# A change to a kernel

A Trainium2 kernel in Tile. Each change is traced through the code before it is run; then its result is given, and at the end why.

## The inputs

From the reference program:

~~~python
D_MODEL = 1024
BATCH = 1
SEQ = 1024
DEPTH = 2
GRID_W = 64
CTX_LEN = 256
HEAD_DIM = 64
SWA_HEADS = 6
SWA_KV_HEADS = 2
WINDOW = 128
GLB_HEADS = 6
GLB_KV_HEADS = 2
MLA_HEADS = 4
MLA_NOPE_DIM = 64
MLA_ROPE_DIM = 32
MLA_V_DIM = 64
MLA_Q_RANK = 256
MLA_KV_RANK = 128
MIX_WIDTH = (SWA_HEADS + GLB_HEADS) * HEAD_DIM + MLA_HEADS * MLA_V_DIM
BLOCK = 128
ROPE_THETA = 10000.0
N_EXPERTS = 16
N_GROUPS = 4
EXPERTS_PER_GROUP = N_EXPERTS // N_GROUPS
TOPK_GROUPS = 1
GROUP_SCORE_TOPK = 2
TOP_K = 2
D_EXPERT = 512
D_SHARED = 512
MOE_BLOCK = 128
EPS = 1e-6
NEG_INF = -1e30
IN_SPLIT_SIZES = (SWA_HEADS * HEAD_DIM, SWA_KV_HEADS * HEAD_DIM, SWA_KV_HEADS * HEAD_DIM,
                  GLB_HEADS * HEAD_DIM, GLB_KV_HEADS * HEAD_DIM, GLB_KV_HEADS * HEAD_DIM,
                  MLA_Q_RANK, MLA_KV_RANK, MLA_ROPE_DIM)
IN_WIDTH = sum(IN_SPLIT_SIZES)
IN_SPLIT_POINTS = tuple(int(p) for p in np.cumsum(IN_SPLIT_SIZES)[:-1])
_drawn_inputs = setup_inputs
def setup_inputs(seed: int = 0) -> dict:
    key = jax.random.key(seed)
    ks = jax.random.split(key, 26)
    L, D, E = DEPTH, D_MODEL, N_EXPERTS
    def nrm(k, shape, s):
        return jax.random.normal(k, shape, jnp.float32) * s
    return {
        "x": nrm(ks[0], (BATCH, SEQ, D), 1.0),
        "c": nrm(ks[1], (BATCH, D), 1.0),
        "ctx": nrm(ks[2], (BATCH, CTX_LEN, D), 1.0),
        "c_ctx": nrm(ks[3], (D,), 1.0),
        "w_mod": nrm(ks[4], (L, D, 6 * D), 0.5 * D ** -0.5),
        "b_mod": nrm(ks[5], (L, 6 * D), 0.02),
        "norm_mix_g": 1.0 + nrm(ks[6], (L, D), 0.1),
        "norm_ffn_g": 1.0 + nrm(ks[7], (L, D), 0.1),
        "w_in": nrm(ks[8], (L, D, IN_WIDTH), D ** -0.5),
        "w_out": nrm(ks[9], (L, MIX_WIDTH, D), MIX_WIDTH ** -0.5),
        "swa_sink": nrm(ks[10], (L, SWA_HEADS), 0.5),
        "glb_q_gain": 1.0 + nrm(ks[11], (L, HEAD_DIM), 0.1),
        "glb_k_gain": 1.0 + nrm(ks[12], (L, HEAD_DIM), 0.1),
        "mla_q_gain": 1.0 + nrm(ks[13], (L, MLA_Q_RANK), 0.1),
        "mla_w_uq": nrm(ks[14], (L, MLA_Q_RANK, MLA_HEADS * (MLA_NOPE_DIM + MLA_ROPE_DIM)), MLA_Q_RANK ** -0.5),
        "mla_kv_gain": 1.0 + nrm(ks[15], (L, MLA_KV_RANK), 0.1),
        "mla_w_ukv": nrm(ks[16], (L, MLA_KV_RANK, MLA_HEADS * (MLA_NOPE_DIM + MLA_V_DIM)), MLA_KV_RANK ** -0.5),
        "router_w": nrm(ks[17], (D, E), D ** -0.5),
        "router_bias": nrm(ks[18], (E,), 0.01),
        "exp_w_gate": nrm(ks[19], (L, E, D, D_EXPERT), D ** -0.5),
        "exp_w_up": nrm(ks[20], (L, E, D, D_EXPERT), D ** -0.5),
        "exp_w_down": nrm(ks[21], (L, E, D_EXPERT, D), D_EXPERT ** -0.5),
        "shr_w_gate": nrm(ks[22], (L, D, D_SHARED), D ** -0.5),
        "shr_w_up": nrm(ks[23], (L, D, D_SHARED), D ** -0.5),
        "shr_w_down": nrm(ks[24], (L, D_SHARED, D), D_SHARED ** -0.5),
        "final_norm_g": 1.0 + nrm(ks[25], (D,), 0.1),
    }
def setup_inputs(seed=0):
    import zlib
    import numpy as np
    out = dict(_drawn_inputs(seed))
    spreads = {}
    factors = {'swa_sink': 8.0, 'glb_q_gain': 5.028, 'glb_k_gain': 6.778, 'mla_q_gain': 4.125}
    for name, (base, spread) in spreads.items():
        noise = np.random.default_rng([zlib.crc32(name.encode()), seed]).standard_normal(out[name].shape)
        drawn = base * np.exp(spread * noise) if base else spread * noise
        out[name] = __import__('jax').numpy.asarray(drawn.astype(out[name].dtype))
    for name, factor in factors.items():
        out[name] = (out[name] * factor).astype(out[name].dtype)
    return out
~~~

## The kernel

This version passes the check below. Parts that the changes do not touch are left out, as marked.

~~~python
from contextlib import ExitStack
import numpy as np
import concourse.bass as bass
import concourse.tile as tile
from concourse import mybir
F32 = mybir.dt.float32
F32R = mybir.dt.float32r
BF16 = mybir.dt.bfloat16
I32 = mybir.dt.int32
AF = mybir.ActivationFunctionType
OP = mybir.AluOpType
AX = mybir.AxisListType
# ... lines 13 to 15 left out
P = 128
D = 1024
KD = D // P
DEPTH = 2
NB = 10
NCB = 2
T = NB * P
CTX = NCB * P
E = 16
# ... lines 25 to 28 left out
GRP = ((0, 448), (448, 896), (896, 1280), (1280, 1696))
# ... lines 30 to 38 left out
WO_AT = (2, 5, 8, 11, 14, 17, 20, 23)
_CONST = (("ident", 128), ("rot", 1536), ("mask", 640),
          ("tok", NB), ("iota", E), ("key16", E), ("key4", 4), ("lev", 8), ("blk", OVF + 1), ("none", 256), ("tri", 128), ("sel", 2))
# ... lines 42 to 46 left out
def host_consts():
# ... lines 48 to 51 left out
    sel = np.zeros((128, 2))
    for j in range(4):
        sel[32 * j, 0] = 1.0
        sel[32 * j + 1, 1] = 1.0
    c["sel"] = sel
# ... lines 57 to 68 left out
    rot = []
    for d in (64, 32):
# ... lines 71 to 79 left out
        rot += [cc.reshape(128, 8, d), ss.reshape(128, 8, d)]
    c["rot"] = np.concatenate(rot, axis=2)
    return np.ascontiguousarray(
        np.concatenate([np.asarray(c[n], np.float32).reshape(128, w) for n, w in _CONST], axis=1))
class Net:
    def __init__(self, tc, I, out, dbg=None):
        self.tc, self.nc, self.I, self.out, self.dbg = tc, tc.nc, I, out, dbg or {}
        self.es = ExitStack()
    def pool(self, es, name, bufs=1, space=None, **kw):
# ... lines 89 to 92 left out
        return es.enter_context(self.tc.tile_pool(name=name, bufs=bufs, **kw))
    def t(self, pool, tag, shape, dt=F32, bufs=None):
        kw = {} if bufs is None else {"bufs": bufs}
        return pool.tile(list(shape), dt, name=tag, tag=tag, **kw)
# ... lines 97 to 111 left out
    def const(self, pool, first, last, q=None):
        a, b = COFF[first][0], COFF[last][1]
        t = self.t(pool, "c_" + first, [P, b - a])
        (q or self.nc.sync).dma_start(t[:], self.I["consts"][:, a:b])
        for n, (x, y) in COFF.items():
            if a <= x and y <= b:
                self.c[n] = t[:, x - a:y - a]
        return t
    def setup(self):
        nc, I = self.nc, self.I
        es = self.es
        self.cp = self.pool(es, "consts")
        self.dr = self.pool(es, "scratch", space=DRAM)
        self.rtp = self.pool(es, "rtp")
        self.sc = self.t(self.rtp, "sc", [P, NB, E])
        cp = self.cp
        self.c = {}
        self.const(cp, "ident", "ident")
        self.early = ExitStack()
        ep = self.pool(self.early, "early")
        tes = ExitStack()
        tp = self.pool(tes, "once")
        c2 = self.const(tp, "tri", "sel")
# ... lines 135 to 143 stand in the diff
        self.oneb = self.t(cp, "oneb", [P, P], BF16)
        nc.vector.memset(self.oneb[:], 1.0)
        self.scT = self.t(ep, "scT", [P, KD, 32])
        nc.vector.memset(self.scT[:], 0.0)
        craw = self.t(tp, "craw", [P, 2, KD])
        nc.scalar.dma_start(craw[:, 0], I["c"].rearrange("o (k p) -> p (o k)", p=P))
        nc.scalar.dma_start(craw[:, 1], I["c_ctx"].rearrange("(k p) -> p k", p=P))
        nc.scalar.activation(self.scT[:, :, 0], craw[:, 0], AF.Silu)
        nc.scalar.activation(self.scT[:, :, 1], craw[:, 1], AF.Silu)
        self.rw = self.t(cp, "rw", [P, KD, 32], F32R)
        rraw = self.t(tp, "rraw", [P, KD, E])
        nc.scalar.dma_start(rraw[:], I["router_w"].rearrange("(k p) e -> p k e", p=P))
        self.split(self.rw[:, :, 0:E], self.rw[:, :, E:2 * E], rraw[:])
        tes.close()
        self.rb = self.t(cp, "rb", [P, E])
        nc.scalar.dma_start(self.rb[:], I["router_bias"].partition_broadcast(P))
        self.mod = [[self.dr.tile([2, D], F32, name=f"mod{l}_{s}", tag=f"mod{l}_{s}") for s in range(6)]
                    for l in range(DEPTH)]
        d = lambda n, s, dt=F32: self.dr.tile(s, dt, name=n, tag=n)
        self.h2 = d("h2", [T + P, D])
        self.S = []
        for l in range(DEPTH):
            self.S.append(dict(
                q=d(f"q{l}", [2, 6, P, T]), k=d(f"k{l}", [2, 2, P, T]),
                v=d(f"v{l}", [8, P, NB, P]), mq=d(f"mq{l}", [2, 4, 96, T]), mk=d(f"mk{l}", [2, 4, 96, T]),
                x=[d(f"x{l}_{b}", [P, D], F32) for b in range(NB)],
                h2=self.h2, f=d(f"f{l}", [T + P, D]), tok=d(f"tok{l}", [NSLOT, 2], F32)))
    def mod_steps(self, pool, ps, l, c0, wtile, q):
        nc, I = self.nc, self.I
        W = MW
        st = {}
# ... lines 175 to 184 left out
        def second():
            m2, hl = ps("m2"), st["hl"]
            nc.tensor.matmul(m2[0:2, 0:W], self.sel[:], hl[:, 0], start=True, stop=False)
            nc.tensor.matmul(m2[0:2, 0:W], self.sel[:], hl[:, 1], start=False, stop=True)
            row = self.t(pool, "mrow", [2, 2, W], bufs=2)
            q.dma_start(row[:, 0], I["b_mod"][l, c0:c0 + W].partition_broadcast(2))
            seg, at = divmod(c0, D)
            if seg in (1, 4):
                g = I["norm_mix_g" if seg == 1 else "norm_ffn_g"][l, at:at + W]
# ... lines 194 to 197 left out
            q.dma_start(self.mod[l][seg][:, at:at + W], row[:, 0])
        return load, first, second
    def first_mods(self, pool, hp, ps, st, w_load, w_split):
        nc, I = self.nc, self.I
        W, n = MW, D // MW
        A, B = st["A"], st["B"] = self.t(hp, "A", [P, D]), self.t(hp, "B", [P, D])
        selb = self.t(pool, "selb", [P, 2, P], F32R)
        nc.scalar.copy(selb[:], self.sel[:].bitcast(F32)[:, :, None].to_broadcast([P, 2, P]))
        todo = [(seg, i * W) for seg in (1, 0) for i in range(n)]
        brow = self.t(pool, "brow", [34, D])
        nc.scalar.dma_start(brow[0:2], I["b_mod"][0, D:2 * D].partition_broadcast(2))
        nc.scalar.dma_start(brow[32:34], I["b_mod"][0, 0:D].partition_broadcast(2))
        grow = self.t(pool, "grow", [P, D])
        nc.scalar.dma_start(grow[:], I["norm_mix_g"][0].partition_broadcast(P))
        ld = []
        def load():
# ... lines 214 to 216 left out
            seg, at = todo[len(ld)]
            c0 = seg * D + at
# ... lines 219 to 233 left out
        for i, (seg, at) in enumerate(todo):
            r = slice(0, 2) if seg else slice(32, 34)
            nc.vector.tensor_tensor(m[r, 0:W], m[r, 0:W], brow[r, at:at + W], op=OP.add)
# ... lines 237 to 244 left out
            if at == 0:
                mt = self.t(hp, "Rr", [P, 16, 64], bufs=2)[:].rearrange("p n d -> p (n d)")
            for s, dst in ((1, A if seg else B), (0, mt)):
                dst, o = dst[:, at:at + W], m2[:, s * W:(s + 1) * W]
                if seg:
                    nc.vector.scalar_tensor_tensor(dst, o, 1.0, grow[:, at:at + W], op0=OP.add, op1=OP.mult)
                else:
                    nc.scalar.copy(dst, o)
            if at + W == D:
                nc.gpsimd.dma_start(self.mod[0][seg][0:1, :], mt[0:1, :])
            if i == 6:
                w_split(0)
    def mrow(self, pool, tag, l, seg, s, bufs=1):
        t = self.t(pool, tag, [P, D], bufs=bufs)
        self.nc.scalar.dma_start(t[:], self.mod[l][seg][s, :].partition_broadcast(P))
        return t
    def norm_r(self, pool, x, h):
        ss = self.t(pool, "ss", [P, 1], bufs=2)
        self.nc.scalar.activation(h[:], x, AF.Square, accum_out=ss[:])
        return self.rinv(pool, ss[:], D)
    def norm_mod(self, x, r, A, B, h):
        nc = self.nc
        nc.vector.scalar_tensor_tensor(h[:], x, r[:], A, op0=OP.mult, op1=OP.mult)
        nc.vector.tensor_tensor(h[:], h[:], B, op=OP.add)
    def transp8(self, hT, h, ps):
        nc = self.nc
        for g in range(2):
            tp = ps(self, "tp", [P, 4, P])
            for j in range(4):
# ... lines 274 to 287 stand in the diff
        pool = self.pool(self.pre_es, "pre", side="right")
        last = l == DEPTH - 1
        rows = {"gate": self.mod[l][5][0 if last else 1, :]}
        if last:
            rows["fg"] = self.I["final_norm_g"]
        else:
            rows["A"], rows["B"] = (self.mod[l + 1][seg][1, :] for seg in (1, 0))
        for b in (NCB, NCB + 1) if last else (0,):
            t = self.pre[b] = self.t(pool, f"x{b}", [P, D])
            nc.sync.dma_start(t[:], self.S[l]["x"][b])
        for n, r in rows.items():
            t = self.pre[n] = self.t(pool, n, [P, D])
            nc.sync.dma_start(t[:], r.partition_broadcast(P))
    def rope(self, out, src, C, Sg, tmp, n, nf):
        nc = self.nc
        d = 4 * nf
        cb = C.rearrange("p (o d) -> p o d", o=1).to_broadcast([P, n, d])
        s5 = src.rearrange("p n (h a f) -> p n h a f", h=2, a=2)
        t5 = tmp.rearrange("p n (h a f) -> p n h a f", h=2, a=2)
        g5 = Sg.rearrange("p (o h a f) -> p o h a f", o=1, h=2, a=2)
        for a in range(2):
            nc.vector.tensor_tensor(t5[:, :, :, a], s5[:, :, :, 1 - a],
                                    g5[:, :, :, a].to_broadcast([P, n, 2, nf]), op=OP.mult)
        nc.vector.tensor_tensor(out, src, cb, op=OP.mult)
        nc.vector.tensor_tensor(out, out, tmp, op=OP.add)
    def qkv(self, l):
        es = ExitStack()
        with es:
            self.projections(l, es)
    def projections(self, l, es):
        nc, I, tc = self.nc, self.I, self.tc
        S = self.S[l]
        pp = self.pool(es, "qkvp", space=PSUM)
        PSB = {"tp": 2, "qkv": 4, "aux": 2}
        ps = lambda s, tag, shape: s.t(pp, tag, shape, bufs=PSB[tag])
        wp = self.pool(es, "qkvw")
        rp = self.pool(es, "qkvr")
        hp = self.pool(es, "qkvh")
# ... lines 326 to 339 stand in the diff
                t = slot(i, F32)
                g, kh = divmod(i, 2)
                a, b = GRP[g]
                nc.sync.dma_start(view(t, i), I["w_in"][l, kh * 512:(kh + 1) * 512, a:b].rearrange(
                    "(k p) n -> p k n", p=P))
            else:
                t = [self.t(hp, "VS", [P, 1024], bufs=2)[:, 0:768], self.t(hp, "sT", [P, 1024], bufs=2)[:, 0:512]]
                nc.sync.dma_start(t[0].rearrange("p (k n) -> p k n", k=2),
                                  I["mla_w_uq"][l].rearrange("(k p) n -> p k n", p=P))
                nc.sync.dma_start(t[1], I["mla_w_ukv"][l])
            raw.append(t)
        def w_split(n):
            while len(split) < min(n + 1, NW):
                i = len(split)
                split.append(i)
                w = 4 * (GRP[i // 2][1] - GRP[i // 2][0]) if i < 8 else 1280
                hi = self.t(wq if i else wp, f"wh{i}", [P, w], F32R)
                lo = slot((i - 1) % 9, F32R)
                wh[i], wl[i] = view(hi, i), view(lo, i)
                if i < 8:
                    self.split(wh[i], wl[i], view(raw[i], i))
                else:
                    for t, a, b in zip(raw[i], (0, 768), (768, 1280)):
                        self.split(wh[i][:, a:b], wl[i][:, a:b], t)
        def mla_w():
            return [(t[:, 0:768].rearrange("p (k n) -> p k n", k=2), t[:, 768:1280]) for t in (wh[8], wl[8])]
        if l == 0:
            mes = ExitStack()
            with mes, tc.manual_schedule(engines={ET.PE, ET.Activation, ET.DVE, ET.Pool}):
                self.first_mods(self.pool(mes, "modw0"), hp, psm, st, w_load, w_split)
        wq = self.pool(es, "qkvx")
        def fetch(b):
            lat = b >= NCB
            s = 0 if lat else 1
            if l and b == 0:
                st.update(self.pre)
            if b == NCB:
                if l:
                    st["gate"] = self.mrow(hp, "gate", l - 1, 5, s)
                st["A"] = self.mrow(hp, "A", l, 1, s)
                st["B"] = self.mrow(hp, "B", l, 0, s)
            if l == 0:
                x = self.t(hp, "x", [P, D], bufs=1)
# ... lines 383 to 390 stand in the diff
        nc.scalar.dma_start(gq[:, 0], I["glb_q_gain"][l].partition_broadcast(P))
        nc.scalar.dma_start(gq[:, 1], I["glb_k_gain"][l].partition_broadcast(P))
        nc.vector.tensor_scalar(gq[:, 0], gq[:, 0], 0.125, None, op0=OP.mult)
        gm = self.t(hp, "gm", [P, 384])
        nc.scalar.dma_start(gm[:, 0:256], I["mla_q_gain"][l].partition_broadcast(P))
        nc.scalar.dma_start(gm[:, 256:384], I["mla_kv_gain"][l].partition_broadcast(P))
        def fronts(b, f):
            x, A, B = f[0], f[-2], f[-1]
            d = {}
            def one():
                if l:
                    (nc.gpsimd if b else nc.vector).tensor_tensor(f[1][:], f[1][:], f[2][:], op=OP.mult)
            def two():
                if l:
                    nc.vector.tensor_tensor(x[:], x[:], f[1][:], op=OP.add)
                    if b >= NCB:
                        nc.sync.dma_start(S["x"][b], x[:])
                d["h"] = f[1] if l else self.t(hp, "h", [P, D], bufs=1)
                d["r"] = self.norm_r(hp, x[:], d["h"])
            def three():
                self.norm_mod(x[:], d["r"], A[:], B[:], d["h"])
            hT = [None, None]
# ... lines 413 to 420 left out
        def product(b, g, hT, half, pt=None):
            kv_only = l == DEPTH - 1 and b < NCB
            a = (384, 0, 128, 256)[g] if kv_only else 0
            c = (448, 192, 384, 416)[g] if kv_only else GRP[g][1] - GRP[g][0]
# ... lines 425 to 432 left out
        if l == 0:
            wt = lambda: self.t(rp, "wmod", [P, KD // 2, MW], bufs=3)
            n = 6 * D // MW
            mods = [self.mod_steps(hp, psm, i // n, i % n * MW, wt, nc.sync) for i in range(2 * D // MW, 2 * n)]
        nmods = len(mods)
        done = {"load": 0, "first": 0}
        def ahead(n):
            while done["load"] < min(n, 2 * nmods):
                mods[done["load"] // 2][0](done["load"] % 2)
                done["load"] += 1
        def mod_slot():
            i = done["first"]
            if i > nmods or not nmods:
                return
            ahead(2 * i + 3)
            if i:
                mods[i - 1][2]()
            if i < nmods:
                mods[i][1]()
            ahead(2 * i + 5)
            done["first"] += 1
        with tc.manual_schedule(engines={ET.PE, ET.Activation, ET.DVE, ET.Pool}):
            hT, fr = fronts(0, first)
# ... lines 456 to 462 stand in the diff
                if b + 1 < NB:
                    hT2, fr = fronts(b + 1, nxt)
                for i in range(8):
                    g, half = divmod(i, 2)
                    if b == 0:
                        w_split(i + 3)
                    if new:
                        if half:
                            product(b, g, hT, 1, pt)
                        else:
                            pt = product(b, g, hT, 0)
                    if b and not half:
                        mod_slot()
                    if i >= 6 and b + 1 < NB:
                        fr[i - 3]()
                    if old:
                        for f in old["late"][i]:
                            f()
                    if new and half:
                        new["ev"][g](pt)
                    if i in (0, 2, 4) and b + 1 < NB:
                        fr[i // 2]()
                    if i == 5 and new:
                        new["rope"]()
                if b + 1 < NB:
                    hT = hT2
                if b + 2 < NB:
                    nxt = fetch(b + 2)
            while nmods and done["first"] <= nmods:
                mod_slot()
    def block_qkv(self, hp, ps, l, b, mla_w, gq, gm):
        nc, S = self.nc, self.S[l]
        lat = b >= NCB
        kv_only = l == DEPTH - 1 and not lat
        j = b - NCB
        blk = slice(b * P, (b + 1) * P)
        Rr = self.t(hp, "Rr", [P, 16, 64], bufs=2)
        VS = self.t(hp, "VS", [P, 8, 2, 64], F32R, bufs=2)
        v3 = lambda p, a, n: p[:, a:a + 64 * n].rearrange("p (n d) -> p n d", d=64)
        g0 = 14 if kv_only else 8
        ng = 16 - g0
        lo = 256 if kv_only else 0
        k0 = lo // P
# ... lines 506 to 514 stand in the diff
                nc.scalar.mul(Rr[:, 0:6], v3(p, 0, 6), 0.125)
            nc.scalar.copy(Rr[:, 6:7], v3(p, 384, 1))
        def evB(p):
            nc.scalar.copy(Rr[:, 7:8], v3(p, 0, 1))
            if not kv_only:
                nc.scalar.copy(Rr[:, 8:12], v3(p, 192, 4))
            self.split(VS[:, 0:2, 0], VS[:, 0:2, 1], v3(p, 64, 2))
        def evC(p):
            if not kv_only:
                nc.scalar.copy(Rr[:, 12:16], v3(p, 0, 4))
            else:
                nc.scalar.copy(Rr[:, 14:16], v3(p, 128, 2))
            self.split(VS[:, 2:4, 0], VS[:, 2:4, 1], v3(p, 256, 2))
        def evD(p):
            lt = d["lt"] = self.t(hp, "lt", [P, 384])
            kr = d["kr"] = self.t(hp, "kr", [P, 3, 32], bufs=1)
            s2 = self.t(hp, "s2", [P, 2], bufs=2)
            nc.scalar.activation(lt[:, 256:384], p[:, 256:384], AF.Square, scale=128.0 ** -0.5, accum_out=s2[:, 1:2])
            if not kv_only:
                nc.scalar.activation(lt[:, 0:256], p[:, 0:256], AF.Square, scale=0.0625, accum_out=s2[:, 0:1])
            nc.scalar.copy(kr[:, 0:1], p[:, 384:416].rearrange("p (o d) -> p o d", o=1))
            z = k0 // 2
            r2 = self.rinv(hp, s2[:, z:2], 1, 2 - z, "r2")
            nc.vector.scalar_tensor_tensor(lt[:, 256:384], p[:, 256:384], r2[:, 1 - z:2 - z], gm[:, 256:384],
                                           op0=OP.mult, op1=OP.mult)
            if not kv_only:
                nc.vector.scalar_tensor_tensor(lt[:, 0:256], p[:, 0:256], r2[:, 0:1], gm[:, 0:256],
                                               op0=OP.mult, op1=OP.mult)
        def rope_swa():
            if lat:
                q0 = 6 if kv_only else 0
# ... lines 546 to 553 stand in the diff
                    s4 = s64.rearrange("p (h a f) -> p h a f", h=2, a=2)
                    o4 = gt[:, qk, 1].rearrange("p (h a f) -> p h a f", h=2, a=2)
                    for a in range(2):
                        nc.gpsimd.tensor_tensor(o4[:, :, a], s4[:, :, a], gsw[:, :, 1 - a], op=OP.mult)
        def glb1():
            Rt = d["Rt"] = tmp()
            nc.scalar.activation(Rt[:, g0:16], Rr[:, g0:16], AF.Square)
            sg = self.t(hp, "sg", [P, 8], bufs=2)
# ... lines 562 to 568 stand in the diff
                self.rope(kr[:, 1:2], kr[:, 0:1], c32,
                          s32, kr[:, 2:3], 1, 8)
                kro = kr[:, 1:2]
            MK = d["MK"] = self.t(hp, "MK", [P, 4, 96], bufs=1)
            nc.gpsimd.tensor_copy(MK[:, :, 64:96], kro.to_broadcast([P, 4, 32]))
            rgb = rg[:, 0:ng, None].to_broadcast([P, ng, 64])
            nc.vector.tensor_tensor(Rr[:, g0:16], Rr[:, g0:16], rgb, op=OP.mult)
            if lat:
                self.rope(Rr[:, 8:14], Rr[:, 8:14], gt[:, 0, 0], gt[:, 0, 1], Rt[:, 8:14], 6, 16)
                self.rope(Rr[:, 14:16], Rr[:, 14:16], gt[:, 1, 0], gt[:, 1, 1], Rt[:, 14:16], 2, 16)
            else:
                gb = lambda i, n: gq[:, i].rearrange("p (o d) -> p o d", o=1).to_broadcast([P, n, 64])
                if not kv_only:
                    nc.vector.tensor_tensor(Rr[:, 8:14], Rr[:, 8:14], gb(0, 6), op=OP.mult)
                nc.vector.tensor_tensor(Rr[:, 14:16], Rr[:, 14:16], gb(1, 2), op=OP.mult)
        def latT():
            lt = d["lt"]
            t = d["latT"] = self.t(hp, "sT", [P, 2, 4, P], F32R, bufs=2)
            tp = ps(self, "aux", [P, 4, P])
            for k in range(k0, 3):
                nc.tensor.transpose(tp[:, k], lt[:, k * P:(k + 1) * P], self.ident)
            self.split(t[:, 0, k0:3], t[:, 1, k0:3], tp[:, k0:3])
        def mla():
# ... lines 592 to 599 stand in the diff
                pq3 = pq[:, 0:384].rearrange("p (n d) -> p n d", d=96)
            pk = ps(self, "aux", [P, 512])
            self.mm3(pk[:], latT[:, 0, 2], latT[:, 1, 2], kvh, kvl, True, True)
            pk3 = pk[:].rearrange("p (n d) -> p n d", d=128)
            if not kv_only:
                if lat:
                    qr = self.t(hp, "qr", [P, 2, 4, 32], bufs=1)
                    nc.scalar.mul(qr[:, 0], pq3[:, :, 64:96], MLA_SCALE)
                    nc.scalar.mul(MQ[:, :, 0:64], pq3[:, :, 0:64], MLA_SCALE)
                    self.rope(MQ[:, :, 64:96], qr[:, 0], c32,
                              s32, qr[:, 1], 4, 8)
                else:
                    nc.scalar.mul(MQ[:], pq3, MLA_SCALE)
            nc.scalar.copy(MK[:, :, 0:64], pk3[:, :, 0:64])
            self.split(VS[:, 4:8, 0], VS[:, 4:8, 1], pk3[:, :, 64:128])
            nc.sync.dma_start(S["v"][:, :, b, :].rearrange("h p d -> p h d"),
                              VS[:].rearrange("p h s d -> p h (s d)").bitcast(F32))
        def spill(dst, n, r, srcs):
            HT = self.t(hp, "sT", [P, 2, 4, P], F32R, bufs=2)[0:r]
            tp = ps(self, "aux", [P, 4, P])
            for a, src in enumerate(srcs):
                nc.tensor.transpose(tp[0:r, a], src, self.ident)
# ... lines 622 to 630 left out
        def mq():
            if not kv_only:
                spill(S["mq"][:, :, :, blk], 4, 96, [d["MQ"][:, a] for a in range(4)])
# ... lines 634 to 636 left out
                "late": ((glb1,), (latT, glb2), (mla,), (lambda: q(0),), (mk,), (lambda: q(1),), (mq,), (k,))}
    def attention(self, l, yT, kq, wo_load, wo_split):
        nc, I = self.nc, self.I
        S = self.S[l]
        es = ExitStack()
        with es:
            self.kq = kq
            ap = self.pool(es, "att")
            pp = self.pool(es, "attp", space=PSUM)
            sk = self.t(ap, "sink", [P, 2, 6])
            nc.gpsimd.dma_start(sk[:, 0], I["swa_sink"][l].partition_broadcast(P))
            nc.vector.tensor_scalar(sk[:, 1], sk[:, 0], -1.0, None, op0=OP.mult)
            self.const(ap, "mask", "mask", nc.gpsimd)
            self.prods = []
            units = [(h, r) for h in range(16) for r in [(2, 6), (6, 10)]]
            loaded = {}
            def load(h):
                if h < 16 and h not in loaded:
                    loaded[h] = self.load_head(ap, l, h, loaded.get(h - 1))
            pend = []
            no = lambda: None
            with self.tc.manual_schedule(engines={ET.PE, ET.Activation, ET.DVE, ET.Pool}):
# ... lines 659 to 665 stand in the diff
                        if h in (0, 6):
                            nxt = self.load_ctx(ap, l, g + 1)
                        if h == 12:
                            load(0)
                        q, kt = self.ctx_head(ap, pp, yT, h, L, sk, py)
                        if pend:
                            pend.pop(0)()
                        q["sl"]()
                        if h > 1:
                            k = todo.pop(0)
                            k["t"]()
                            k["pv"]()
                            k["split"]()
                        q["exp"]()
                        pend.append(q["norm"])
                        todo.append(kt)
# ... lines 682 to 688 stand in the diff
                        h, r = units[n]
                        load(h + 1)
                        Pd = {}
                        qs = [self.softmax(ap, pp, l, h, qb, loaded[h], Pd, sk) for qb in range(*r)]
                    parts = len(qs) or 1
                    done = 0
                    LAG = 3 if n < len(units) and units[n][0] < 6 else 2
                    for i in range(parts):
                        if i == min(LAG, parts - 1) and n >= 1:
                            left = todo[done:]
                            todo = left + lag
                            done = 0
                            lag = []
                        q = qs[i] if qs else None
                        k = len(todo) - done
                        m = -(-k // (parts + LAG - i)) if i >= LAG else -(-k // (LAG - i))
                        if not qs:
                            m = k
                        self.tick(q, pend, todo[done:done + m])
                        done += m
                    todo = todo[done:]
                    if n < len(units):
                        lag = self.pv(ap, pp, yT, h, r, loaded[h], Pd)
                    if n == len(units) - 1:
                        for k in range(4):
                            for j in range(2):
                                f = wo_split(k, j)
                                at = WO_AT[2 * k + j]
                                (todo if at < len(todo) else lag).insert(
                                    at if at < len(todo) else at - len(todo), dict(t=no, split=f, pv=no))
                    if n in (15, 17, 19, 21):
                        wo_load((n - 15) // 2)
                    if l == 0 and n in (14, 16, 18):
                        t = (self.h2, self.S[0]["f"], self.S[1]["f"])[(n - 14) // 2]
                        nc.scalar.dma_start(
                            t[T:T + P, :].rearrange("p (a d) -> p a d", d=CTX),
                            self.c["mask"][:, 0:CTX].rearrange("p (o d) -> p o d", o=1).to_broadcast([P, D // CTX, CTX]))
# ... lines 726 to 750 left out
    def load_head(self, ap, l, h, old, q=None):
        nc, S = self.nc, self.S[l]
        L = dict(old) if old else {}
        dma = (q or nc.sync).dma_start
        cut = (0, 7 * P, T) if q else (0, T)
        a0 = CTX if l == DEPTH - 1 else 0
        if h < 12:
            g = h // 6
            kv = (h % 6) // 3
            if h % 3 == 0:
                L["K"] = self.t(self.kq, "K", [P, 2, T], F32R, bufs=2)
                L["V"] = self.t(ap, "V", [P, NB, P], F32R, bufs=2)
            Q = L["Q"] = self.t(self.kq, "Q", [P, 2, T], F32R, bufs=2)
            for a, b in zip(cut, cut[1:]):
                if a:
                    dma = nc.sync.dma_start
                if h % 3 == 0:
                    K, V = L["K"], L["V"]
                    r = slice(64 * kv, 64 * kv + 64)
                    dma(K[0:64, 0, a:b].bitcast(F32), S["k"][0, g, r, a:b])
                    dma(K[64:128, 0, a:b].bitcast(F32), S["k"][0, g, r, a:b])
                    dma(K[0:64, 1, a:b].bitcast(F32), S["k"][1, g, r, a:b])
                u = slice(64 * (h % 2), 64 * (h % 2) + 64)
                aq = max(a, a0)
                for z in range(2):
                    dma(Q[64 * z:64 * z + 64, 0, aq:b].bitcast(F32), S["q"][z, h // 2, u, aq:b])
                if h % 3 == 0:
                    dma(V[:, a // P:b // P].bitcast(F32), S["v"][2 * g + kv, :, a // P:b // P])
        else:
            m = h - 12
            K = self.t(self.kq, "K", [P, 2, T], F32R, bufs=2)
            Q = self.t(self.kq, "Q", [P, 2, T], F32R, bufs=2)
            a = CTX if l == DEPTH - 1 else 0
            for z in range(2):
                nc.sync.dma_start(K[0:96, z].bitcast(F32), S["mk"][z, m])
                nc.sync.dma_start(Q[0:96, z, a:].bitcast(F32), S["mq"][z, m, :, a:])
            V = self.t(ap, "V", [P, NB, P], F32R, bufs=2)
            nc.sync.dma_start(V[:].bitcast(F32), S["v"][4 + m])
            L = {"K": K, "Q": Q, "V": V}
        return L
    def load_ctx(self, ap, l, g, q=None):
        nc, S = self.nc, self.S[l]
        dma = (q or nc.sync).dma_start
        flat = lambda t: t[:].rearrange("p a b -> p (a b)")
        K = flat(self.t(self.kq, "K", [P, 2, T], F32R, bufs=2))
        Q = flat(self.t(self.kq, "Q", [P, 2, T], F32R, bufs=2))
        V = flat(self.t(ap, "V", [P, NB, P], F32R, bufs=2))
        t = slice(0, CTX)
        if g < 2:
            nk = 2
            K = K[:, 0:4 * CTX].rearrange("p (v z t) -> p v z t", v=2, z=2)
            Q = Q[:, 0:6 * CTX].rearrange("p (h t) -> p h t", t=CTX)
            ks = [S["k"][z, g, :, t].rearrange("(v d) t -> d v t", v=2) for z in range(2)]
            dma(K[0:64, :, 0].bitcast(F32), ks[0])
            dma(K[64:128, :, 0].bitcast(F32), ks[0])
            dma(K[0:64, :, 1].bitcast(F32), ks[1])
            for z in range(2):
                dma(Q[64 * z:64 * z + 64].bitcast(F32),
                    S["q"][z, 3 * g:3 * g + 3, :, t].rearrange("h (u d) t -> d (h u) t", u=2))
        else:
            nk = 4
            K = K[:, 0:8 * CTX].rearrange("p (v z t) -> p v z t", v=4, z=2)
            Q = Q[:, 0:8 * CTX].rearrange("p (v z t) -> p v z t", v=4, z=2)
            for z in range(2):
                dma(K[0:96, :, z].bitcast(F32), S["mk"][z, :, :, t].rearrange("h p t -> p h t"))
                dma(Q[0:96, :, z].bitcast(F32), S["mq"][z, :, :, t].rearrange("h p t -> p h t"))
        V = V[:, 0:nk * CTX].rearrange("p (v b d) -> p v b d", v=nk, b=NCB)
        dma(V.bitcast(F32), S["v"][2 * g:2 * g + nk, :, 0:NCB].rearrange("v p b d -> p v b d"))
        return K, Q, V
    def ctx_head(self, ap, pp, yT, h, L, sk, py):
        nc = self.nc
        K, Q, V = L
# ... lines 823 to 884 left out
    def softmax(self, ap, pp, l, h, qb, L, Pd, sk):
        nc = self.nc
        K, Q = L["K"], L["Q"]
# ... lines 888 to 965 left out
    def pv(self, ap, pp, yT, h, r, L, Pd):
        nc = self.nc
        V = L["V"]
# ... lines 969 to 971 left out
        tiles = [(kb, q0, q1) for kb in range(NCB)]
# ... lines 973 to 979 left out
        st = {}
# ... lines 981 to 1016 left out
    def wout_load(self, l, pool, kq):
        raw = [self.t(pool, f"wo{i}", [P, D]) for i in range(KD)]
# ... lines 1019 to 1023 left out
        def split(k, j):
# ... lines 1025 to 1027 left out
            def f():
                lo = self.t(pool, f"wo{(i - 1) % (KD + 1)}", [P, D], F32R)
                h = hi[k][:, j, 0:D]
# ... lines 1031 to 1036 left out
    def wout(self, l, yT, w):
        nc, I = self.nc, self.I
        S = self.S[l]
# ... lines 1040 to 1042 left out
        with es:
# ... lines 1044 to 1048 left out
            for s in ((0,) if last else (1, 0)):
                rows[s] = [self.mrow(rp, n, l, seg, s, bufs=2 - last) for n, seg in (("gate", 2), ("A", 4), ("B", 3))]
            def fetch(b):
                x = self.t(rp, "x", [P, D], bufs=3)
                if l == 0:
                    src = I["x"][0, (b - NCB) * P:(b - NCB + 1) * P] if b >= NCB else I["ctx"][0, b * P:(b + 1) * P]
                else:
                    src = S["x"][b]
                nc.sync.dma_start(x[:], src)
                yh = self.t(rp, "yh", [P, 2, KD, P], F32R, bufs=2)
                self.split(yh[:, 0], yh[:, 1], yT[:, :, b * P:(b + 1) * P])
                return x, yh
            def product(f, n, gate):
# ... lines 1062 to 1067 left out
                def add():
                    g = self.t(rp, "g", [P, 512], bufs=2)
                    nc.vector.tensor_tensor(g[:], o[:], gate[:, c], op=OP.mult)
                    nc.gpsimd.tensor_tensor(x[:, c], x[:, c], g[:], op=OP.add)
                return add
            def norm(b, x, A, B):
                nc.gpsimd.dma_start(S["x"][b], x[:])
                h = self.t(rp, "h", [P, D], bufs=2)
                self.norm_mod(x[:], self.norm_r(rp, x[:], h), A[:], B[:], h)
# ... lines 1077 to 1097 left out
            with self.tc.manual_schedule(engines={ET.PE, ET.Activation, ET.DVE, ET.Pool}):
                f = fetch(b0)
                h = hT = None
                for b in range(b0, NB + 2):
                    if b < NB:
                        gate, A, B = rows[0 if b >= NCB else 1]
                        add0 = product(f, 0, gate)
# ... lines 1105 to 1111 left out
                    if b < NB:
                        add1 = product(f, 1, gate)
                        x = f[0]
                        if b + 1 < NB:
                            f = fetch(b + 1)
# ... lines 1117 to 1119 left out
                    if b < NB:
                        add1()
                        h = norm(b, x, A, B)
# ... lines 1123 to 1125 left out
    def route(self, l, rt, ps):
        nc = self.nc
        S = self.S[l]
        V, G = nc.vector, nc.gpsimd
# ... lines 1130 to 1179 left out
        A = self.t(rt, "A", [P, nb, E], BF16)
        tt(A[:], oh[0][:], oh[1][:], op=OP.add)
        yield
        p1 = ps(self, "tp", [P, nb, E])
        nc.tensor.matmul(p1[:], self.trib[:], A[:], start=True, stop=True)
        p2 = ps(self, "tp", [P, nb, E])
        nc.tensor.matmul(p2[:], self.oneb[:], A[:], start=True, stop=True)
# ... lines 1187 to 1237 left out
        slot = self.t(rt, "slot", [P, nb, 2], I32)
# ... lines 1239 to 1259 left out
    def cell(self, wp, n, dt=F32R):
        return self.t(wp, f"c{n}", [P, 1024], dt)
# ... lines 1262 to 1293 left out
    def y_out(self, hp, l, o, idx, w):
        y = self.t(hp, "y", [P, D], bufs=2)
# ... lines 1296 to 1300 left out
    def moe(self, l):
        nc, I, tc = self.nc, self.I, self.tc
        S = self.S[l]
# ... lines 1304 to 1306 left out
        with es:
            pp = self.pool(es, "moep", space=PSUM)
            wp = self.pool(es, "moew")
# ... lines 1310 to 1314 left out
            def fetch(src=None, idx=None, hr=None):
                hr = hr or self.t(hp, "hr", [P, D], bufs=2)
                if idx is None:
                    nc.sync.dma_start(hr[:], src)
                else:
                    nc.gpsimd.indirect_dma_start(out=hr[:], out_offset=None, in_=S["h2"][:, :],
                                                 in_offset=bass.IndirectOffsetOnAxis(ap=idx, axis=0))
                return hr
# ... lines 1323 to 1348 left out
            def top_up():
                while todo and len(raws) < RAWS and len(free) > 2:
                    kind, e, i, u = x = todo.pop(0)
                    n = free.pop(0)
                    raws.append((x, n, self.cell(wp, n, F32)))
                    self.load_half(raws[-1][2], kind, i, u, shr if e < 0 else srcs[e])
            def piece(n=1):
                for _ in range(n):
                    if raws and len(free) > 1:
                        x, c, r = raws.pop(0)
                        held[x] = [free.pop(0), free.pop(0)]
                        hi, lo = W[x] = [self.cell(wp, m) for m in held[x]]
# ... lines 1361 to 1373 left out
            def sh_out(b, o, n):
                c = slice(n * 512, n * 512 + 512)
                if n == 0:
                    sh[0] = self.t(hp, "y", [P, D], bufs=2)
# ... lines 1378 to 1381 left out
            with tc.manual_schedule(engines={ET.PE, ET.Activation, ET.DVE, ET.Pool}):
                routing = self.route(l, rt, ps)
                blocks = list(range(b0, NB))
                hr = {b0: fetch(S["h2"][b0 * P:(b0 + 1) * P, :])}
# ... lines 1386 to 1390 left out
                for b in blocks + [NB]:
                    if b < NB:
                        if b + 1 < NB:
                            hr[b + 1] = fetch(S["h2"][(b + 1) * P:(b + 2) * P, :])
# ... lines 1395 to 1424 left out
                    if b == NB - 1:
                        hr = [fetch(idx=self.gidx[:, i:i + 1]) for i in range(2)]
                rt_es.close()
                def ahead():
                    cells = [free.pop(0) for _ in OV]
                    raw = [self.cell(wp, c, F32) for c in cells]
# ... lines 1431 to 1433 left out
                    hr = fetch(idx=self.gidx[:, 2 * E:2 * E + 1])
                    self.prefetch(l)
                    return raw, [c for c in range(CELLS) if c not in cells], hr
                first = self.routed(l, hp, ps, two, outp, fetch, hidden, both, hr, piece, release, ahead, gus, ds_)
            nov = nc.values_load(self.flag[0:1, E:E + 1], min_val=0, max_val=OVF,
                                 skip_runtime_bounds_check_because="bounded by the number of assignments")
            with tc.For_i(0, nov, 1) as i:
                self.overflow(l, hp, wp, i, *first, fetch, both, two, outp, ps)
    def routed(self, l, hp, ps, two, outp, fetch, hidden, both, hr, piece, release, ahead, gus, ds_):
        nc, tc = self.nc, self.tc
        S = self.S[l]
# ... lines 1445 to 1450 left out
        for e in range(E + 1):
# ... lines 1452 to 1455 left out
            if more:
                hr = [fetch(idx=self.gidx[:, 2 * e + 2 + i:2 * e + 3 + i]) for i in range(2)]
# ... lines 1458 to 1521 left out
        nc, I = self.nc, self.I
# ... lines 1523 to 1527 left out
    def overflow(self, l, hp, wp, i, raw, cells, hr, fetch, both, two, outp, ps):
# ... lines 1529 to 1535 left out
        fetch(idx=ge[:, 1:2], hr=hr)
# ... lines 1537 to 1539 left out
        for n, x in enumerate(OV):
            w[x] = hi, lo = [self.cell(wp, c) for c in cells[2 * n:2 * n + 2]]
# ... lines 1542 to 1551 left out
    def final(self):
        nc, I = self.nc, self.I
        es = ExitStack()
        with es:
            fp = self.pool(es, "fin")
            gate, fg = self.pre["gate"], self.pre["fg"]
            for b in range(NCB, NB):
                x, y = self.gather(fp, DEPTH - 1, b, 4)
                nc.gpsimd.tensor_tensor(y[:], y[:], gate[:], op=OP.mult)
                nc.vector.tensor_tensor(x[:], x[:], y[:], op=OP.add)
                o = self.t(fp, "o", [P, D], bufs=2)
                ss = self.t(fp, "ss", [P, 1], bufs=2)
                nc.scalar.activation(o[:], x[:], AF.Square, accum_out=ss[:])
                r = self.rinv(fp, ss[:], D)
# ... lines 1566 to 1603 left out
def kernel(**inputs):
# ... lines 1605 to 1607 left out
    arrays, I = {}, {}
    for name in _INS + ["consts"]:
        a = host_consts() if name == "consts" else np.ascontiguousarray(inputs[name])
        arrays[f"in_{name}_dram"] = a
        I[name] = nc.dram_tensor(f"in_{name}_dram", a.shape, mybir.dt.from_np(a.dtype), kind="ExternalInput").ap()
    out = nc.dram_tensor("out_0_dram", (1, 1024, D), F32, kind="ExternalOutput").ap()
# ... lines 1614 to 1617 left out
~~~

## The check

Each version is built for the chip and then run in the instruction-level simulator with its race detector on. The run must end, and the outputs must be finite and agree with the reference within bounds. A version can fail by a data race, a semaphore race, a deadlock, NaN or inf, wrong values, a read of memory that it has not written, or a refusal by the build. The simulator fills memory that was never written with NaN and refuses most reads of bytes that still belong to an earlier tile. Tile gives a tile its slot at its first write; tiles of one tag take their slots in the order in which the code first writes them, while other ready work may be reordered; a deadlock over slots is found when the kernel is built. The race detector takes semaphore waits and drains, with what follows from them, as order. Queue order serves between TensorE's matmuls and transposes, except in the row-tile case below; on another engine it does not order a compute instruction's write after an earlier compute instruction's read, whatever the distance. It also counts as data races, when nothing orders them, two engines on one PSUM bank and 32-partition quadrant, reads included; two matmuls from different row tiles of one tiling mode into one bank and quadrant; and two Pool instructions in which different Q7 cores both read or both write the same 16 partitions, the cores being counted from each operand's start partition. A wait on an engine's compute instruction covers its earlier compute instructions. Most reads of SBUF or PSUM bytes last written under another tensor's name are refused, padding included.

## Change 1, to the kernel above

~~~diff
--- before.py
+++ after.py
@@ -135,9 +135,7 @@
         self.ident = self.c["ident"]
         self.mhalf = self.t(cp, "mhalf", [P, 1])
         nc.vector.memset(self.mhalf[:], -0.5)
-        self.mone = self.t(cp, "mone", [P, 1])
-        nc.vector.memset(self.mone[:], -1.0)
-        self.sel = self.t(cp, "selr", [P, 2], F32R)
+        self.sel = self.t(ep, "selr", [P, 2], F32R)
         nc.scalar.copy(self.sel[:], c2[:, 128:130])
         self.trib = self.t(cp, "trib", [P, P], BF16)
         nc.scalar.copy(self.trib[:], c2[:, 0:128])
@@ -274,14 +272,14 @@
                 k = 4 * g + j
                 nc.tensor.transpose(tp[:, j], h[:, k * P:(k + 1) * P], self.ident)
             self.split(hT[:, 0, 4 * g:4 * g + 4], hT[:, 1, 4 * g:4 * g + 4], tp[:])
-    def gather(self, pool, l, b, bufs=1):
-        nc, S = self.nc, self.S[l]
+    def gather(self, pool, l, b, bufs=1, q=None):
+        S, q = self.S[l], q or self.nc.sync
         x = self.pre.get(b)
         if not x:
             x = self.t(pool, "x", [P, D], bufs=bufs)
-            nc.sync.dma_start(x[:], S["x"][b])
-        y = self.t(pool, "y", [P, D], bufs=bufs)
-        nc.sync.dma_start(y[:], S["f"][b * P:(b + 1) * P, :])
+            q.dma_start(x[:], S["x"][b])
+        y = self.t(pool, "y", [P, D], bufs=max(bufs, 2))
+        q.dma_start(y[:], S["f"][b * P:(b + 1) * P, :])
         return x, y
     def prefetch(self, l):
         nc = self.nc
@@ -326,14 +324,14 @@
         psm = lambda tag: self.t(pp, {"m1": "tp", "m2": "aux"}[tag], [P, 512], bufs=2)
         st = {}
         wh, wl, raw, split = {}, {}, [], []
-        WSL = 4 * 448
         def view(t, i):
             if i < 8:
                 w = GRP[i // 2][1] - GRP[i // 2][0]
                 return t[:, 0:4 * w].rearrange("p (k n) -> p k n", k=4)
             return t[:, 0:1280]
         def slot(n, dt):
-            return self.t(wq if n in (6, 7) else wp, f"ws{n}", [P, WSL], dt)
+            w = max(GRP[i // 2][1] - GRP[i // 2][0] for i in (n % 8, min(n + 1, 7) % 8))
+            return self.t(wq if n in (6, 7) else wp, f"ws{n}", [P, 4 * w], dt)
         def w_load():
             i = len(raw)
             if i < 8:
@@ -383,8 +381,9 @@
                 src = I["x"][0, (b - NCB) * P:(b - NCB + 1) * P] if lat else I["ctx"][0, b * P:(b + 1) * P]
                 nc.scalar.dma_start(x[:], src)
                 return x, st["A"], st["B"]
-            return (*self.gather(hp, l - 1, b), st["gate"], st["A"], st["B"])
+            return (*self.gather(hp, l - 1, b, q=nc.scalar if b == 1 else nc.sync), st["gate"], st["A"], st["B"])
         first = fetch(0)
+        nxt = fetch(1) if l else None
         while len(raw) < NW:
             w_load()
         gq = self.t(hp, "gq", [P, 2, 64])
@@ -456,7 +455,7 @@
             for i, f in enumerate(fr):
                 f()
                 w_split(i - 1)
-            nxt = fetch(1)
+            nxt = nxt or fetch(1)
             old = new = None
             for b in range(NB + 1):
                 old, new = new, self.block_qkv(hp, ps, l, b, mla_w, gq, gm) if b < NB else None
@@ -506,9 +505,9 @@
         d = {}
         tmp = lambda: self.t(hp, "Rt", [P, 16, 64], bufs=1)
         if lat:
-            rot = self.t(hp, "rot", [P, 192], bufs=2)
+            rot = self.t(hp, "rot", [P, 192], bufs=2 - l)
             at = COFF["rot"][0] + 192 * j
-            nc.scalar.dma_start(rot[:], self.I["consts"][:, at:at + 192])
+            (nc.sync if l else nc.scalar).dma_start(rot[:], self.I["consts"][:, at:at + 192])
             c64, s64, c32, s32 = rot[:, 0:64], rot[:, 64:128], rot[:, 128:160], rot[:, 160:192]
         def evA(p):
             if not kv_only:
@@ -546,8 +545,8 @@
                 self.rope(Rr[:, q0:8], Rr[:, q0:8], c64,
                           s64, tmp()[:, q0:8], 8 - q0, 16)
         def tables():
-            gt = d["gt"] = self.t(hp, "gt", [P, 2, 2, 64], bufs=1)
             if lat:
+                gt = d["gt"] = self.t(hp, "gt", [P, 2, 2, 64], bufs=1)
                 for qk in range(2):
                     gsw = gq[:, qk].rearrange("p (h a f) -> p h a f", h=2, a=2)
                     nc.gpsimd.tensor_tensor(gt[:, qk, 0], c64, gq[:, qk], op=OP.mult)
@@ -562,7 +561,7 @@
             nc.vector.tensor_reduce(sg[:, 0:ng], Rt[:, g0:16], axis=AX.X, op=OP.add)
             d["rg"] = self.rinv(hp, sg[:, 0:ng], 64, ng, "rg")
         def glb2():
-            Rt, rg, gt = d["Rt"], d["rg"], d["gt"]
+            Rt, rg, gt = d["Rt"], d["rg"], d.get("gt")
             kr = d["kr"]
             kro = kr[:, 0:1]
             if lat:
@@ -592,8 +591,8 @@
             latT = d["latT"]
             (uqh, kvh), (uql, kvl) = mla_w()
             MK = d["MK"]
-            MQ = d["MQ"] = self.t(hp, "MQ", [P, 4, 96], bufs=1)
             if not kv_only:
+                MQ = d["MQ"] = self.t(hp, "MQ", [P, 4, 96], bufs=1)
                 pq = ps(self, "aux", [P, 512])
                 for k in range(2):
                     self.mm3(pq[:, 0:384], latT[:, 0, k], latT[:, 1, k], uqh[:, k], uql[:, k], k == 0, k == 1)
@@ -659,7 +658,7 @@
                 todo = []
                 lag = []
                 if l < DEPTH - 1:
-                    L = self.load_ctx(ap, l, 0, nc.gpsimd)
+                    L = self.load_ctx(ap, l, 0)
                     py = {}
                     for h in range(16):
                         g = min(h // 6, 2)
@@ -682,7 +681,7 @@
                         if h in (5, 11):
                             L = nxt
                 else:
-                    loaded[0] = self.load_head(ap, l, 0, None, nc.gpsimd)
+                    loaded[0] = self.load_head(ap, l, 0, None, nc.sync)
                 for n in range(len(units) + 3):
                     qs = []
                     if n < len(units):
~~~

### Trace

1. The diff, hunk by hunk.
   - `setup`: `mone` goes, and `selr` [P,2] moves from pool `consts` to pool `early`.
   - `gather`: takes a queue `q`; tag `y` gets `max(bufs, 2)` slots.
   - `slot`: the width of `ws{n}` becomes 4 times a maximum over two group widths.
   - `fetch`: block 1 is loaded on the scalar queue, and at l=1 `fetch(1)` moves ahead of the weight loads.
   - `nxt = nxt or fetch(1)`.
   - `rot`: `2 - l` slots, on the sync queue at l=1.
   - `gt` is allocated only for `lat`, and `glb2` uses `d.get("gt")`.
   - `MQ` is allocated only when not `kv_only`.
   - `load_ctx` and the first `load_head` move from gpsimd to sync.

2. `selr`. It is written by `nc.scalar.copy(self.sel[:], c2[:, 128:130])` while `once` is open. `scT` is also allocated in `early` while `once` is open, so that nesting is sound. Its printed readers are `first_mods` and `second()`, both within projections at l=0. Could `early` close too soon? The close is not printed. `scT` already lives there and feeds the same modulation work. The last `second()` runs in the last `mod_slot()`, inside that call too. No printed line reads `mone`. The sink is negated with an immediate, `sk[:, 0], -1.0`. Nothing fails on the printed lines.

3. Widths of `ws{n}`. Slot n<8 holds raw i=n, then the low part of i=n+1, from `slot((i - 1) % 9, F32R)`. Widths by i are 448 for 0..3, 384 for 4,5 and 416 for 6,7.
   - n=0: indices (0,1), 448, holds both.
   - n=3: indices (3,4), 448, holds raw 3.
   - n=4: indices (4,5), 384, holds both.
   - n=5: indices (5,6), 416, holds raw 5 at 384 and low 6 at 416.
   - n=6: (6,7), 416.
   - n=7: (7,7), 416, which is 1664 elements; low 8 needs 1280.
   - n=8: 8%8=0 and min(9,7)=7, 448; low 0 needs 1792 and gets 1792.

   No view goes past its tile, and each n has one size in both dtypes.

4. Early `fetch(1)` at l=1. `fetch(0)` runs `st.update(self.pre)`, so gate, A and B exist. Block 0 takes its `x` from `pre` and `y` slot 0. `fetch(1)` takes the single `x` slot and `y` slot 1. With one `y` slot, y(1) would wait for the transposes of h(0), since `d["h"] = f[1]`; with two it need not. `fetch(2)` comes at the end of b=0 and reuses the `x` slot. x(1) was last read by `fr[2]` at i=4 of that trip, and y(0) by the transposes before the loop. The middle trip b=4 fetches 6 after block 5's fronts, and the last fetch is block 9 at b=7. No first write stands ahead of a read that it blocks. At l=0 `nxt` is None, so `fetch(1)` runs where it did.

5. Does the scalar queue break the read of `S["x"][1]` and `S["f"]`? Those are DRAM tiles written by earlier DMAs. The Trainium skill's DMA page says that one queue does not order a read after an earlier DMA's write, only the completion semaphore does. Here the dependency is tracked per tile, so the wait is generated on whichever engine issues. The same closes `load_ctx` and `load_head` on sync. There `cut` still splits because `q` is truthy, and `dma = nc.sync.dma_start` merely repeats the queue.

6. One `rot` slot at l=1. In iteration b+1, `block_qkv(b+1)` writes rot(b+1) in code order before the late parts of block b run. `glb2`(b) reads `c32` and `s32` at i=1, and `mla`(b) reads them at i=2. Is this a cycle? The write waits for these reads and is issued by sync. The engines held in order are `{ET.PE, ET.Activation, ET.DVE, ET.Pool}`, so sync is outside that set and its DMA can be held back. Had it stayed on scalar, the Activation queue would stop before the work that `mla`(b) needs; the queue change removes that.

7. Readers of rot(b+1). `rope_swa` runs through `new["rope"]()` at i=5, after `mla`(b) at i=2 on DVE. First lat trip b=2: rot(2) has no predecessor. b=3: rot(3) waits for `mla`(2) at i=2 and is read at i=5. b=9 is the same, and in trip 10 no new rot is written. Other sync work that `mla`(b) needs comes before it, such as the v store of block b-2 that frees `VS`, and the fetches of the blocks. The spills of block b do not need rot(b+1).

8. `tables` reads `c64` on Pool, and its call site lies in left-out lines. `gt` has one slot read by `glb2`(b) at i=1, so a call after i=1's late part is safe for that slot. A call between that and i=2 would matter only if Pool then owed `mla`(b) something; the printed lines do not show such a placement.

9. Conditional tiles. For b<2, `gt` is read by no branch, since both ropes using it are under `if lat`. `MQ` is read in `mla` and `mq` under `not kv_only`. Lines such as `nc.scalar.mul(MQ[:], pq3, MLA_SCALE)` are guarded too. At l=1, b=0 and 1, neither name is touched.

10. Space at l=1, in bytes per partition. Growth is 4096 for the second `y`. Savings are 768 for `rot`, 1024 for ws4, and 512 each for ws5, ws6 and ws7. With a few tens more from `mone` and `selr`, the net growth is about 0.7 KiB. A sum of what is printed:
    - `ws` tiles: 5*7168+6144+3*6656 = 61952.
    - `wh` tiles: 4*7168+2*6144+2*6656+5120 = 59392.
    - Large `hp` tiles: VS, sT, Rr and y at 8192 each, Rt, x, gate, A and B at 4096 each, 53248.
    - `hp` gq, gm, rot, gt, lt, kr, MK, MQ, qr: 9856.
    - `pre`: 16384.
    - `sc` and the printed constants: about 2.8 KB.

    This gives about 203.6 KB before `hT` and the small tiles. With two 4096-byte halves for `hT` it is near 212 KB, against 208 KiB = 212992. The `hT` allocation, the `rinv` temporaries and the routing results kept are left out, so the total cannot be closed. It is tight, but nothing printed exceeds the limit.

11. Weighing. No race appears: moved DMAs keep tracked dependencies, and no compute operand changes engine. Slot views and conditional tiles hold. The riskiest new access is the write of rot(b+1) into the only slot, closed by sync being outside the in-order engines and by the first DVE reader coming at i=5, after `mla`(b) at i=2. The remaining doubts are the narrow space at l=1 and the unseen call of `tables`. The forecast is a pass, with a space refusal as the main alternative.

Verdict before the run: it passes the check (chance of passing: 80 in 100).

### Result

The version passed the check.

## Why change 1 passed

A near version deadlocked:

~~~text
DeadlockException: Deadlock detected!
Tile x_18268 (needed by I-18269, InstDMACopy from kernel.py::280) is waiting for a slot of tag 'x' (without tag= or offset=, a tile's tag is its name) of pool 'qkvh' (bufs=1); all of that tag's slots are held by x_18001.
Tile rot_18007 (needed by I-18008, InstDMACopy from kernel.py::510) is waiting for a slot of tag 'rot' (without tag= or offset=, a tile's tag is its name) of pool 'qkvh' (bufs=1); all of that tag's slots are held by rot_17796.
[cut]
~~~

From that version to this one:

~~~diff
--- before.py
+++ after.py
@@ -508,5 +508,5 @@
             rot = self.t(hp, "rot", [P, 192], bufs=2 - l)
             at = COFF["rot"][0] + 192 * j
-            nc.scalar.dma_start(rot[:], self.I["consts"][:, at:at + 192])
+            (nc.sync if l else nc.scalar).dma_start(rot[:], self.I["consts"][:, at:at + 192])
             c64, s64, c32, s32 = rot[:, 0:64], rot[:, 64:128], rot[:, 128:160], rot[:, 160:192]
         def evA(p):
@@ -659,5 +659,5 @@
                 lag = []
                 if l < DEPTH - 1:
-                    L = self.load_ctx(ap, l, 0, nc.gpsimd)
+                    L = self.load_ctx(ap, l, 0)
                     py = {}
                     for h in range(16):
@@ -682,5 +682,5 @@
                             L = nxt
                 else:
-                    loaded[0] = self.load_head(ap, l, 0, None, nc.gpsimd)
+                    loaded[0] = self.load_head(ap, l, 0, None, nc.sync)
                 for n in range(len(units) + 3):
                     qs = []
~~~

The weak place is the single `rot` slot at l=1, from `bufs=2 - l`. At the top of each trip `block_qkv` for block b+1 writes its `rot` tile, ahead in the code of block b's `glb1`, `glb2` and `mla`. `glb2` and `mla` of block b still read `c32` and `s32`, so the new load must wait for them.

In the near version that load is on `nc.scalar`, and Activation is in `manual_schedule(engines={ET.PE, ET.Activation, ET.DVE, ET.Pool})`, so it keeps code order. Behind it stand `nc.scalar.activation(Rt[:, g0:16], Rr[:, g0:16], AF.Square)` and `nc.scalar.mul(qr[:, 0], ...)`, on which the old tile's last reads depend. That is a cycle. The message names the slot wait in it: rot_18007 waits while rot_17796 holds the only slot. The wait of x_18268 on x_18001 is likely downstream, since the current x tile's remaining readers sit behind the stopped queue.

`(nc.sync if l else nc.scalar).dma_start(rot[:], ...)` takes the load out of that order at l=1. At l=0 it stays on Activation, with two slots. The deciding rule comes from the code's engine set and the message. The two changed attention loads do not touch tag `rot`.

The trace in hindsight. Step 6 decided it: it named the one-slot `rot` load, its wait for block b's reads, and the stop that a scalar-queue load would cause; the near run confirms this. Recounted, 61952, 59392, 53248 and 9856 bytes hold, as does the net growth of about 0.7 KiB. 

Step 8 rested on the unprinted call of `tables`. Step 10 could not be closed, because the `hT` allocation, the `rinv` temporaries and the kept routing results are left out. The pass settles both doubts for the build and the simulator; a run on a chip is not run.

To carry over. When a tag drops to one slot and its next tile is loaded before the previous tile's last readers in code order, check whether the issuing engine is held in order and still owes work to those readers.
